# A change to a kernel

A Trainium2 kernel in raw Bass. Each change is traced through the code before it is run; then its result is given, and at the end why.

## The inputs

From the reference program:

~~~python
D_MODEL = 1024
BATCH = 1
SEQ = 1024
DEPTH = 2
DEC_BATCH = 8
DEC_SEQ = 1
PAST_LEN = 2048
PAGE_SIZE = 128
N_AB = (DEPTH + 1) // 2
N_C = DEPTH // 2
D_A = D_MODEL // 2
DK_A = 128
H_A = D_A // DK_A
DV_A = D_A // H_A
CHUNK_A = 64
D_B = D_MODEL // 2
HD_B = 64
H_B = D_B // HD_B
N_KV_B = 2
REP_B = H_B // N_KV_B
CMP_BLOCK = 32
CMP_STRIDE = 16
CMP_HIDDEN = 2 * HD_B
SEL_BLOCK = 64
N_SEL = 16
N_LOCAL = 2
WINDOW = 512
WIN_BLOCK = 128
QB_SEL = 64
D_C = D_MODEL
CHUNK_C = 128
G_C = 8
GC_DIM = D_C // G_C
D_FF = 4 * D_MODEL
A_COLS = 4 * D_A
KV_COLS = 2 * N_KV_B * HD_B
B_COLS = D_B + 3 * KV_COLS + 3 * H_B
AB_COLS = A_COLS + B_COLS
ATT_SCALE = HD_B ** -0.5
EPS = 1e-6
BIG = 1e6
kernel_name = "hgrn2_nsa_gmlp_hybrid_step"
_drawn_inputs = setup_inputs
def setup_inputs(seed: int = 0) -> dict:
    key = jax.random.key(seed)
    ks = jax.random.split(key, 32)
    nrm = lambda k, shape, scale: jax.random.normal(k, shape, jnp.float32) * scale
    n_pages = PAST_LEN // PAGE_SIZE
    n_pool = (DEC_BATCH * n_pages * 5) // 4
    w_buf = min(WINDOW, PAST_LEN)
    page_table = jax.random.permutation(ks[0], n_pool)[:DEC_BATCH * n_pages].reshape(DEC_BATCH, n_pages).astype(jnp.int32)
    return {
        "x_prompt": nrm(ks[1], (BATCH, SEQ, D_MODEL), 1.0),
        "x_sample": nrm(ks[2], (DEC_BATCH, DEC_SEQ, D_MODEL), 1.0),
        "cache_cmp_kv": nrm(ks[3], (N_AB, n_pool, PAGE_SIZE, 2, N_KV_B, HD_B), 1.0),
        "cache_sel_kv": nrm(ks[4], (N_AB, n_pool, PAGE_SIZE, 2, N_KV_B, HD_B), 1.0),
        "state_win_kv": nrm(ks[5], (N_AB, DEC_BATCH, w_buf, 2, N_KV_B, HD_B), 1.0),
        "state_hgrn": nrm(ks[6], (N_AB, DEC_BATCH, H_A, DK_A, DV_A), 0.5),
        "page_table": page_table,
        "norm_mix": 1.0 + nrm(ks[7], (DEPTH, D_MODEL), 0.1),
        "norm_ffn": 1.0 + nrm(ks[8], (DEPTH, D_MODEL), 0.1),
        "norm_final": 1.0 + nrm(ks[9], (D_MODEL,), 0.1),
        "w_in_ab": nrm(ks[10], (N_AB, D_MODEL, AB_COLS), D_MODEL ** -0.5),
        "w_out_ab": nrm(ks[11], (N_AB, D_A + D_B, D_MODEL), (D_A + D_B) ** -0.5),
        "hgrn_lower_bounds": nrm(ks[12], (N_AB, D_A), 0.5),
        "hgrn_norm": 1.0 + nrm(ks[13], (N_AB, DV_A), 0.1),
        "cmp_pe": nrm(ks[14], (N_AB, 2, CMP_BLOCK, HD_B), 0.1),
        "cmp_w1": nrm(ks[15], (N_AB, 2, CMP_BLOCK * HD_B, CMP_HIDDEN), (CMP_BLOCK * HD_B) ** -0.5),
        "cmp_w2": nrm(ks[16], (N_AB, 2, CMP_HIDDEN, HD_B), CMP_HIDDEN ** -0.5),
        "w_in_c": nrm(ks[17], (N_C, D_MODEL, 2 * D_C), D_MODEL ** -0.5),
        "ln_c_g": 1.0 + nrm(ks[18], (N_C, D_C), 0.1),
        "ln_c_b": nrm(ks[19], (N_C, D_C), 0.1),
        "w_s": nrm(ks[20], (N_C, G_C, CHUNK_C, CHUNK_C), CHUNK_C ** -0.5),
        "b_s": 1.0 + nrm(ks[21], (N_C, G_C, CHUNK_C), 0.1),
        "w_out_c": nrm(ks[22], (N_C, D_C, D_MODEL), D_C ** -0.5),
        "w_ffn1": nrm(ks[23], (DEPTH, D_MODEL, D_FF), D_MODEL ** -0.5),
        "w_ffn2": nrm(ks[24], (DEPTH, D_FF, D_MODEL), D_FF ** -0.5),
    }
def setup_inputs(seed=0):
    import zlib
    import numpy as np
    out = dict(_drawn_inputs(seed))
    spreads = {}
    factors = {}
    for name, (base, spread) in spreads.items():
        noise = np.random.default_rng([zlib.crc32(name.encode()), seed]).standard_normal(out[name].shape)
        drawn = base * np.exp(spread * noise) if base else spread * noise
        out[name] = __import__('jax').numpy.asarray(drawn.astype(out[name].dtype))
    for name, factor in factors.items():
        out[name] = (out[name] * factor).astype(out[name].dtype)
    return out
~~~

## The kernel

This version passes the check below. Parts that the changes do not touch are left out, as marked.

~~~python
from contextlib import ExitStack
import concourse.bass as bass
from concourse import mybir
F32 = mybir.dt.float32
F32R = mybir.dt.float32r
BF16 = mybir.dt.bfloat16
I32 = mybir.dt.int32
U8 = mybir.dt.uint8
ALU = mybir.AluOpType
ACT = mybir.ActivationFunctionType
AX = mybir.AxisListType
P = 128
# ... lines 13 to 29 left out
def build(nc, x_prompt, x_sample, cache_cmp, cache_sel, state_win, state_hgrn, page_table,
# ... lines 31 to 35 left out
    with ctx:
# ... lines 37 to 133 left out
        w_hi = sem("w_hi")
        w_ready = sem("w_ready")
        unit_done = sem("unit_done")
# ... lines 137 to 173 left out
        def sp_units(sp, first, sources, rows=8):
# ... lines 175 to 184 left out
        def sp_ffn(sp, layer, first):
            w1 = w_ffn1[layer].rearrange("(k p) n -> p k n", p=P)
            w2 = w_ffn2[layer].rearrange("(k p) n -> p k n", p=P)
            def fast_unit(u):
# ... lines 189 to 193 left out
                else:
                    sp.wait_ge(v_pool, pool_at(layer, f"{u - 2}.low6"))
                sp.dma_start(raw_unit(first, u)[:, :, :], w1[:, :, 256 * u:256 * u + 256])\
                    .then_inc(m_rows[(u - 1) % 2], 16)
            def tiles_made(u, m):
# ... lines 199 to 203 left out
                else:
                    sp.wait_ge(sD, dve_at(layer, f"square1_{u}"))
# ... lines 206 to 220 left out
            def spill_last_tiles(u):
                for m in range(2):
                    tiles_made(u, m)
                    sp.dma_start(a_spill[2 * (u - 14) + m].rearrange("p (h t) -> p h t", h=2), hidden(u, m))\
                        .then_inc(s_x[u - 14], 16)
            def part_back(x):
                c, o = divmod(x, 7)
                slot = x % 6
# ... lines 229 to 234 left out
                if x < 6:
                    sp.wait_ge(v_done, product_done(layer, 15, (1, 1, 3, 3, 4, 4)[x]))
                else:
                    sp.wait_ge(v_done, out_done(layer, (x - 6) // 7, (x - 6) % 7, 3))
                sp.wait_ge(s_wr[x % 4], part_landed(layer, x) - 16)
                sp.dma_start(part_raw[slot][:, :, :], a_spill[o].rearrange("p (h t) -> p h t", h=2) if c == 7 else b_spill[c, o])\
                    .then_inc(s_wr[x % 4], 16)
            def out_rows(c, g):
                if c == 0:
                    sp.wait_ge(v_pool, pool_at(layer, f"{15 - g}.low6"))
                elif c == 1:
                    sp.wait_ge(v_done, product_done(layer, 15, 6))
# ... lines 247 to 249 left out
                sp.dma_start(out_raw(first, c, g)[:, :, :], w2[:, 4 * c:4 * c + 4, 512 * g:512 * g + 512])\
                    .then_inc(m_rows[g], 16)
            sp_units(sp, first, [w1[:, :, P * j:P * j + P] for j in range(2)])
# ... lines 253 to 278 left out
                    for q in range(4):
                        sp.dma_start(hT[:, 2 * q:2 * q + 2, :].rearrange("p k t -> p (k t)"),
                                     m_spill[:, 2 * q * T:(2 * q + 2) * T]).then_inc(s_reload[q], 16)
                if x % 7 == 2 and 9 <= x < 51:
                    out_rows(x // 7 + 1, 0)
                    out_rows(x // 7 + 1, 1)
            sp.wait_ge(v_pool, pool_at(layer, "c6.low5_0"))
        def pool_fast(pool, layer, first):
            for u in range(1, 16):
                raw = raw_unit(first, u)
                if u == 1:
                    pool.wait_ge(sD, dve_at(layer, "s4_3"))
                a11, a12 = raw[:, 0:4, 0:P], raw[:, 4:8, 0:P]
                a21, a22 = raw[:, 0:4, P:2 * P], raw[:, 4:8, P:2 * P]
                def low(i, x):
                    pool.wait_ge(sA, act_at(layer, f"b{u}_{i}"))
                    pool.tensor_tensor(fast_weights(first, u, i, 1), x, fast_weights(first, u, i, 0).bitcast(F32),
                                       ALU.subtract).then_inc(v_pool, 1)
                def total(after, out, x, y, op):
                    pool.wait_ge(v_pool, pool_at(layer, f"{u}.{after}"))
# ... lines 299 to 311 stand in the diff
            def low(c, i, g):
                x = out_block(first, c, i, g)
                if i in (3, 4, 5, 6):
                    pool.wait_ge(v_pool, pool_at(layer, f"c{c}.{SUM_OF[i]}_{g}"))
                pool.wait_ge(sA, act_at(layer, f"w{out_entry(c, i, g)}"))
                pool.tensor_tensor(out_weights(first, out_entry(c, i, g), 1), x,
                                   out_weights(first, out_entry(c, i, g), 0).bitcast(F32), ALU.subtract).then_inc(v_pool, 1)
            def total(c, g, after, out, x, y, op):
                pool.wait_ge(v_pool, pool_at(layer, f"c{c}.{after}_{g}"))
                pool.tensor_tensor(out, x, y, op).then_inc(v_pool, 1)
            def plain_low(q):
                pool.wait_ge(sA, act_at(layer, f"w{98 + q}"))
                pool.tensor_tensor(out_weights(first, 98 + q, 1), plain_block(first, q),
                                   out_weights(first, 98 + q, 0).bitcast(F32), ALU.subtract).then_inc(v_pool, 1)
            for c in range(7):
                blocks_ = [[out_block(first, c, i, g) for i in (0, 2, 3, 1)] for g in range(2)]
                low(c, 0, 0)
                low(c, 0, 1)
                for g in range(2):
                    a11, a12, a21, a22 = blocks_[g]
                    total(c, g, "low0", a11, a11, a21, ALU.subtract)
                    if c == 0:
                        pool.wait_ge(v_done, product_done(layer, 15, 0))
                    total(c, g, "s3", second_sum(g), a22, a11, ALU.subtract)
                    low(c, 4, g)
                for i in (6, 1):
                    for g in range(2):
                        low(c, i, g)
                for g in range(2):
                    a11, a12, a21, a22 = blocks_[g]
                    total(c, g, "s3", a21, a21, a22, ALU.add)
                for g in range(2):
                    a11, a12, a21, a22 = blocks_[g]
                    low(c, 2, g)
                    total(c, g, "low2", a12, a12, second_sum(g), ALU.subtract)
                for i in (3, 5):
                    for g in range(2):
                        low(c, i, g)
# ... lines 350 to 359 left out
        def pool_split(pool, first, count):
            def unit(u, o):
# ... lines 362 to 369 left out
                pool.tensor_tensor(whl[:, s, 1, :], raw, whl[:, s, 0, :].bitcast(F32),
                                   ALU.subtract).then_inc(w_ready, 1)
# ... lines 372 to 383 left out
        def t_product(pe, slot, bset, rhs, k0, kn, stride, c0, inc, tiles=None, release=None):
            for k in range(kn):
                if tiles:
                    pe.wait_ge(tiles[0], tiles[1] + (k + 1))
                for n, (wh, ah) in enumerate(PASSES):
                    w = whl[:, slot, wh, k * stride + c0:k * stride + c0 + P]
# ... lines 390 to 404 left out
        def t_product_pair(pe, slot, rhs, inc, tiles, inside, freed=None, passes=PASSES, halves=False):
# ... lines 406 to 409 left out
            for k, b in steps:
# ... lines 411 to 418 left out
                for n, (wh, ah) in enumerate(passes):
                    for c in range(3):
                        last = pe.matmul(bank_of(3 * b + c), whl[:, slot + b, wh, k * P:(k + 1) * P],
# ... lines 422 to 425 left out
        def n_product(pe, slot, bank, tile, inc, n_inc):
            lo, m = tile * P, (P if tile < NT else NB)
            for k in range(KT):
                for n, (wh, ah) in enumerate(PASSES):
                    w = whl[:, slot:slot + 2, wh, k * P:(k + 1) * P]
# ... lines 431 to 434 left out
        def n_products_by_k(pe, slot, inc, tiles, inside):
            for k in range(KT):
# ... lines 437 to 439 left out
                for t in range(6):
                    if k == 0 and t % 3 == 0:
                        pe.wait_ge(f_h, 7 + t // 3 + F0)
                    for n, (wh, ah) in enumerate(PASSES):
                        last = pe.matmul(psum[:, t, 0:256].rearrange("m (a b) -> m a b", a=2),
                                         (xhi, xlo)[ah][:, k, t * P:(t + 1) * P],
                                         whl[:, slot:slot + 2, wh, k * P:(k + 1) * P],
# ... lines 447 to 463 left out
        def dve_low(dve, n, k):
            dve.wait_ge(n_hi, 8 * n + k + 1)
            dve.scalar_tensor_tensor(xlo[:, k, :], hT[:, k, :], gains[:, n, k:k + 1], xhi[:, k, :].bitcast(F32),
                                     ALU.mult, ALU.subtract).then_inc(n_lo, 1)
# ... lines 468 to 554 left out
            for k, until in enumerate((1, 1, 4, 8, 12, 17, 17, 17)):
                act_high(act, 0, h_first, 0, k, k + 1)
                if k >= 2:
                    act.wait_ge(s_x[min(k - 1, 2)], 16)
                for j in range(done, until):
                    square(j)
                done = until
                if k == KT - 2:
                    act.wait_ge(x_rd, 1)
                    act.activation(rstd[:, 1, 0:NT], rstd[:, 0, 0:NT], ACT.Sqrt, bias=epsc[:, 0:1], scale=1.0 / D)\
                        .then_inc(n_std, 1)
                    act.activation(rstd[0:NB, 1, NT:NT + 1], rstd[0:NB, 0, NT:NT + 1], ACT.Sqrt, bias=epsc[0:NB, 0:1],
                                   scale=1.0 / D).then_inc(n_std, 1)
        F0 = 1
        f_h = sem("mlp_residual")
        v_pool = sem("mlp_weight_blocks")
        v_done = sem("mlp_block_product")
        WINDOW_ROWS = 32
        CACHE_ROWS = (128 * NB + 256, 128 * NB)
        ORDER = (0, 4, 6, 1, 2, 3, 5)
# ... lines 575 to 581 stand in the diff
                    order += {0: [f"copy1_{u}"], 2: [f"relu_{u}", f"square_{u}"], 3: [f"copy5_{u}"]}.get(i, [])
# ... lines 583 to 590 stand in the diff
            return order
        def parts_at(e):
            if e >= 93:
                return [49 + e - 93] if e < 97 else []
            return [(e + 5) // 2] if e % 2 else []
        def dve_mlp():
            order = [f"s{x}_{k}" for x in (1, 2, 4) for k in range(4)] + ["l4", "l1", "l2"]
            order += [f"s3_{k}" for k in range(4)] + ["l3"]
            for u in range(1, 16):
                order += [f"u2_{u}"]
# ... lines 601 to 607 stand in the diff
                for p in range(4):
# ... lines 609 to 616 stand in the diff
            order = [f"{u}.{x}" for u in range(1, 16) for x in POOL_UNIT]
            order += [f"c{c}.{x}" for c in range(7) for x in POOL_OUT]
            return order + [f"plain{q}" for q in range(8)] + ["scaled", "with_residual"]
        def act_at(layer, name):
            return len(ACT_S) + layer * len(ACT_M) + ACT_M[name]
        def dve_at(layer, name):
            return len(DVE_S) + layer * len(DVE_M) + DVE_M[name]
        def pool_at(layer, name):
            return layer * (len(POOL_M) - 2) + POOL_M[name]
        def raw_unit(first, u):
            return raw_even if u % 2 else raw_odd[(first + 2) % 4]
        def fast_weights(first, u, i, x):
            place_ = (7 * (u - 1) + i) % 6
            slot = (first + (3, 0, 1)[place_ // 2]) % 4
            off = 512 * (place_ % 2)
            return whl[:, slot, x, off:off + 512].rearrange("p (k m) -> p k m", k=4)
        def product_done(layer, u, i):
            return 309 * layer + 7 * (u - 1) + i + 1
        def out_done(layer, c, o, p):
            return 309 * layer + 105 + 28 * c + 4 * o + p + 1
        def tile_done(layer, q):
            return 309 * layer + 301 + q + 1
        def part_landed(layer, x):
            return WINDOW_ROWS + 16 * (layer * (14 if x % 4 == 0 else 13) + x // 4 + 1)
        def out_landed(layer, c, g):
            return CACHE_ROWS[g] + 16 * ((16 - g) * layer + (8 - g) + c + 1)
        def last_tiles_spilled(layer, x):
            return 16 + (144, 704)[x] * (layer + 1)
        def out_raw(first, c, g):
            if c % 2:
                return out_odd[g]
            return out_even1[(first + 2) % 4] if g else out_even0
        def out_block(first, c, i, g):
            if i == 4:
                return second_sum(g)
            k0, odd = {0: (0, 0), 1: (2, 1), 2: (2, 0), 3: (0, 1), 5: (2, 0), 6: (0, 0)}[i]
            return out_raw(first, c, g)[:, :, :].rearrange("p k (a b m) -> p k a b m", a=2, b=2)[:, k0:k0 + 2, :, odd, :]
# ... lines 654 to 660 stand in the diff
            if n < 98:
                return ring_place(first, n, x).rearrange("p (k a m) -> p k a m", k=2, a=2)
            return ring_place(first, n, x).rearrange("p (k m) -> p k m", k=4)
        def plain_block(first, q):
            return out_raw(first, 7, q // 4)[:, :, P * (q % 4):P * (q % 4) + P]
        def second_sum(g):
            return xhi_plain[:, g, 0:512].rearrange("p (k a m) -> p k a m", k=2, a=2)
        BLOCK = {0: (0, 0), 4: (0, 1), 6: (1, 1), 1: (1, 0), 2: (0, 0), 3: (1, 1), 5: (0, 1)}
        BEFORE = {2: 0, 5: 4, 3: 6}
        AFTER = {0: 2, 4: 5, 6: 3, 1: 1}
        def out_total(i, p):
            row, h = BLOCK[i]
            return xlo_plain[:, 2 * p + row, h * HT:(h + 1) * HT]
        def out_row(n):
            return xlo_plain[:, n, :]
        def hidden_rows(u):
            return rows_H[:, 4 * (u % 3) - 4:4 * (u % 3), :] if u % 3 else xhi_plain[:, 0:4, HT:T]
        def hidden(u, m):
            return hidden_rows(u)[:, 2 * m:2 * m + 2, :]
        def hidden_block(u, m, h):
# ... lines 681 to 703 left out
        def pe_ffn(pe, layer, first):
# ... lines 705 to 708 left out
            for u in range(1, 16):
                for i in range(7):
                    pair = banks_of(u)[i]
                    pe.wait_ge(v_pool, pool_at(layer, f"{u}.low{i}"))
# ... lines 713 to 750 left out
                    last.then_inc(v_done, 1)
            LAST = ("c12_15", None, "u3_15", "c21_15")
            for c in range(7):
                for o, i in enumerate(ORDER):
                    pe.wait_ge(sD, dve_at(layer, f"g{7 * c + o}"))
                    for p in range(4):
                        if p % 2 == 0:
                            pe.wait_ge(v_pool, pool_at(layer, f"c{c}.low{i}_{p // 2}"))
# ... lines 759 to 773 left out
                        last.then_inc(v_done, 1)
            for q in range(8):
# ... lines 776 to 791 left out
                last.then_inc(v_done, 1)
        def act_ffn(act, layer, first):
            gain = gains[:, 2 * layer + 1, :]
            def high(u, i):
                if u > 15:
                    return
                raw = raw_unit(first, u)
                x = (raw[:, 0:4, 0:P], raw[:, 4:8, P:2 * P], raw[:, 4:8, 0:P], raw[:, 4:8, P:2 * P],
                     raw[:, 0:4, 0:P], raw[:, 4:8, 0:P], raw[:, 0:4, P:2 * P])[i]
                n = 7 * (u - 1) + i
                if i < 3:
                    act.wait_ge(m_rows[(u - 1) % 2], CACHE_ROWS[(u - 1) % 2] + 16 * ((16 if u % 2 else 15) * layer + (u - 1) // 2 + 1))
                else:
                    act.wait_ge(v_pool, pool_at(layer, f"{u}." + ("s1", "s2", "s4", "s3")[i - 3]))
                if n < 6:
                    act.wait_ge(unit_done, first + n // 2)
                else:
                    act.wait_ge(v_done, 309 * layer + n - 5)
                act.activation(fast_weights(first, u, i, 0), x, ACT.Copy).then_inc(sA, 1)
            def sums_high(x, after):
                act.wait_ge(sD, dve_at(layer, after))
                act.activation(shi[:, x, :, :], ssum[:, x, :, :], ACT.Copy).then_inc(sA, 1)
            def first_relu(m):
                act.wait_ge(unit_done, first + 2)
                act.activation(hidden(0, m).rearrange("p h (c t) -> p c h t", c=3),
                               pset(m).rearrange("p c (h t) -> p c h t", h=2), ACT.Relu).then_inc(sA, 1)
            def first_square(m):
                act.wait_ge(sA, act_at(layer, f"r{m}"))
                act.activation(hidden(0, m), hidden(0, m), ACT.Square).then_inc(sA, 1)
            def rows_free(u):
                if u <= 2:
                    act.wait_ge(s_spill, 16 * (5 + 2 * layer))
                    act.wait_ge(sD, dve_at(layer, "s3_3"))
                else:
                    c = (u - 3) // 2
                    act.wait_ge(s_x[1], 16 + 704 * layer + 96 * (c + 1))
                    if u % 2:
                        act.wait_ge(s_x[0], 16 + 144 * layer + 16 * (c + 1))
            def out_high(n):
                if n < 98:
                    c, o, g = n // 14, n % 14 // 2, n % 2
                    i = ORDER[o]
                    x = out_block(first, c, i, g)
                    if i < 3:
                        act.wait_ge(m_rows[g], out_landed(layer, c, g))
                    else:
                        act.wait_ge(v_pool, pool_at(layer, f"c{c}.{SUM_OF[i]}_{g}"))
                else:
# ... lines 840 to 846 stand in the diff
                    act.wait_ge(v_done, tile_done(layer, n - 104))
                act.activation(out_weights(first, n, 0), x, ACT.Copy).then_inc(sA, 1)
            def part_high(x):
                act.wait_ge(s_wr[x % 4], part_landed(layer, x))
                act.activation(part_hi[x % 6][:, :, :], part_raw[x % 6][:, :, :], ACT.Copy).then_inc(sA, 1)
            for k in range(4):
# ... lines 853 to 865 stand in the diff
            first_square(0)
            high(1, 4)
            high(1, 5)
            first_square(1)
            for u in range(1, 16):
                for i in range(7):
                    if i == 0:
                        act.wait_ge(v_done, product_done(layer, u, i))
                        if u >= 2:
                            act.wait_ge(sD, dve_at(layer, f"u3_{u - 1}"))
                        act.activation(quarters(copy1), two_banks(banks_of(u)[0]), ACT.Copy).then_inc(sA, 1)
                    if u == 1 and i == 1:
                        act.wait_ge(n_sum, 2 * layer + 1)
                        sums_high(S_T3, "s3_3")
                    if i == 2:
                        act.wait_ge(v_done, product_done(layer, u, i))
                        rows_free(u)
                        act.activation(quarters(hidden_block(u, 0, 0)), two_banks(banks_of(u)[2]), ACT.Relu).then_inc(sA, 1)
                        act.wait_ge(sA, act_at(layer, f"relu_{u}"))
                        act.activation(hidden_block(u, 0, 0), hidden_block(u, 0, 0), ACT.Square).then_inc(sA, 1)
                    if i == 3:
                        act.wait_ge(v_done, product_done(layer, u, i))
                        if u >= 2:
                            act.wait_ge(sD, dve_at(layer, f"c22_{u - 1}"))
# ... lines 890 to 902 stand in the diff
                out_high(e + 6)
                for x in parts_at(e):
                    part_high(x)
        def last_tile(dve):
            dve.wait_ge(v_pool, pool_at(1, "with_residual"))
            for c in range(3):
                cols = slice(c * TC, (c + 1) * TC)
                q, v = link("dve", dve.tensor_tensor(pset(1)[:, c, :], pset(1)[:, c, :], fwide[:, cols], ALU.mult))
                dve.wait_ge(q, v)
                dve.tensor_tensor(hT[:, KT - 1, cols], out_row(KT - 1)[:, cols], pset(1)[:, c, :], ALU.add)\
                    .then_inc(f_h if c == 2 else y_hT, 1)
        def dve_ffn(dve, layer, first, behind=None):
            gain = gains[:, 2 * layer + 1, :]
            x11, x12 = hT[:, 0:4, 0:HT], hT[:, 0:4, HT:T]
            x21, x22 = hT[:, 4:8, 0:HT], hT[:, 4:8, HT:T]
            def operand_sum(x, k0, dst, minus):
                for k in range(4):
                    dve.scalar_tensor_tensor(ssum[:, dst, k, :], x[:, k, :], gain[:, k0 + k:k0 + k + 1], ssum[:, minus, k, :],
                                             ALU.mult, ALU.subtract).then_inc(sD, 1)
            def sums_low(x, after):
                dve.wait_ge(sA, act_at(layer, after))
                dve.tensor_tensor(slo[:, x, :, :], ssum[:, x, :, :], shi[:, x, :, :].bitcast(F32), ALU.subtract)\
# ... lines 925 to 932 left out
            sums_low(S_T4, "t4")
            dve_factor_squared(dve, layer, fwide)
            sums_low(S_T1, "t1")
            sums_low(S_T2, "t2")
# ... lines 937 to 939 left out
            def event(ins):
                ins.then_inc(sD, 1)
            def after(u, name):
                dve.wait_ge(sD, dve_at(layer, f"{name}_{u}"))
            def part_low(x):
                dve.wait_ge(sA, act_at(layer, f"g{x}"))
                event(dve.tensor_tensor(part_lo[x % 6][:, :, :], part_raw[x % 6][:, :, :],
                                        part_hi[x % 6][:, :, :].bitcast(F32), ALU.subtract))
            def rows_free(u):
                if u <= 2:
                    dve.wait_ge(s_spill, 16 * (5 + 2 * layer))
                else:
                    c = (u - 3) // 2
                    dve.wait_ge(s_x[1], 16 + 704 * layer + 96 * (c + 1))
                    if u % 2:
                        dve.wait_ge(s_x[0], 16 + 144 * layer + 16 * (c + 1))
            def hidden_sums(c):
                b11, b12 = [hidden_part(2 * c, h) for h in range(2)]
                b21, b22 = [hidden_part(2 * c + 1, h) for h in range(2)]
                if c == 0:
                    dve.wait_ge(sA, act_at(layer, "q1"))
                dve.wait_ge(sA, act_at(layer, f"square_{2 * c + 1}"))
                dve.wait_ge(s_x[1], 16 + 704 * layer + 96 * c)
                dve.wait_ge(sD, dve_at(layer, f"square1_{2 * c + 1}"))
                event(dve.tensor_tensor(hidden_sum("T1", c), b12, b11, ALU.subtract))
                dve.wait_ge(sD, dve_at(layer, f"T1_{c}"))
                event(dve.tensor_tensor(hidden_sum("T2", c), b22, hidden_sum("T1", c), ALU.subtract))
# ... lines 967 to 972 stand in the diff
                if u == 2:
                    dve.wait_ge(n_ms, 2 * layer + 2)
                    dve.reciprocal(fwide[:, :], fwide[:, :]).then_inc(n_R, 1)
                dve.wait_ge(v_done, product_done(layer, u, 4))
                dve.wait_ge(sA, act_at(layer, f"copy1_{u}"))
                if u >= 2:
                    after(u - 1, "c22")
                event(dve.tensor_tensor(quarters(part_u), quarters(copy1), b, ALU.add))
                if u == 15:
                    part_low(0)
                dve.wait_ge(v_done, product_done(layer, u, 5))
                rows_free(u)
                after(u, "u2")
                event(dve.tensor_tensor(quarters(hidden_block(u, 0, 1)), quarters(part_u), c, ALU.add))
                after(u, "c12")
                event(dve.scalar_tensor_tensor(hidden_block(u, 0, 1), hidden_block(u, 0, 1), 0.0, hidden_block(u, 0, 1),
                                               ALU.max, ALU.mult))
                dve.wait_ge(v_done, product_done(layer, u, 6))
                event(dve.tensor_tensor(quarters(part_u), quarters(copy1), b, ALU.add))
                after(u, "u3")
                event(dve.tensor_tensor(quarters(hidden_block(u, 1, 0)), quarters(part_u), d, ALU.add))
                dve.wait_ge(sA, act_at(layer, f"copy5_{u}"))
# ... lines 995 to 1002 stand in the diff
                c, i = j // 7, ORDER[j % 7]
                for p in range(4):
                    dve.wait_ge(v_done, out_done(layer, c, j % 7, p))
                    if c == 0 and i not in BEFORE:
                        event(dve.tensor_copy(quarters(out_total(i, p)), two_banks(p)))
                    else:
                        if i in BEFORE:
                            dve.wait_ge(sD, dve_at(layer, f"m{c}_{BEFORE[i]}_{p}"))
                        else:
                            dve.wait_ge(sD, dve_at(layer, f"m{c - 1}_{AFTER[i]}_{p}"))
                        event(dve.tensor_tensor(quarters(out_total(i, p)), quarters(out_total(i, p)), two_banks(p), ALU.add))
                    if (j, p) == (48, 1):
# ... lines 1015 to 1020 stand in the diff
                if layer == 1 and n == 7:
                    last_tile(dve)
                    continue
                p = n // 2
                dve.wait_ge(sD, dve_at(layer, f"m6_{(5, 3)[n % 2]}_{p}"))
                s, v = link("dve", dve.tensor_tensor(pset(n % 2), pset(n % 2), thirds(out_row(n)), ALU.add))
                dve.wait_ge(s, v)
                s, v = link("dve", dve.tensor_tensor(pset(n % 2), pset(n % 2), thirds(fwide[:, :]), ALU.mult))
                dve.wait_ge(s, v)
                dve.wait_ge(s_reload[p], 32 if layer == 0 else 64)
                dve.tensor_tensor(thirds(hT[:, n, :]), thirds(hT[:, n, :]), pset(n % 2), ALU.add).then_inc(f_h, 1)
                if behind and 1 <= n < 6:
                    behind(n - 1)
            if behind:
                behind(5)
                behind(6)
        part_cv = 40
        c_in = sem("gmlp_small_landed")
        c_tril = sem("gmlp_tril")
# ... lines 1040 to 1071 left out
        def pool_gmlp_low(pool):
            for g in range(8):
                pool.wait_ge(c_hi, g + 1)
                pool.tensor_tensor(xlo[:, g, :], uT[:, g, :], xhi[:, g, :].bitcast(F32), ALU.subtract)\
# ... lines 1076 to 1158 left out
        def dve_gmlp(dve):
# ... lines 1160 to 1184 left out
            for t in range(NT + 1):
                m = P if t < NT else NB
                src = vC[:, t, :] if t < NT else vCs[:, :]
                s, v = link("dve", dve.tensor_scalar(src, src, vagg[0:m, t, 0:1], vagg[0:m, t, 3:4],
                                                     ALU.subtract, ALU.mult))
# ... lines 1190 to 1357 left out
        def dve_gate_weights(dve):
# ... lines 1359 to 1365 left out
            dve.tensor_tensor(wgs[:, :, 32:56], wg_raw[:, :, :], wgs[:, :, 0:24].bitcast(F32), ALU.subtract)\
                .then_inc(a_wgs, 1)
        def dve_bounds(dve):
# ... lines 1369 to 1373 left out
            s, v = link("dve", dve.tensor_tensor(lbound[:, 0, :], lbound[:, 1, :], lbound[:, 1, :], ALU.subtract))
            dve.wait_ge(s, v)
            link("dve", dve.tensor_scalar(lbound[:, 1, :], lbound[:, 0, :], -1.0, 1.0, ALU.mult, ALU.add))
        def dve_ab(dve):
            small_lb = small[:, 5 * KT + 1:5 * KT + 1 + NH]
            dve.tensor_tensor(lbound[:, 1, :], small_lb, small_lb, ALU.subtract).then_inc(s_lb0, 1)
# ... lines 1380 to 1469 left out
        def dve_masks(dve):
            dve.wait_ge(s_lm, LM_POOL)
            for b in range(2):
# ... lines 1473 to 1475 left out
                for l in range(2, LEVELS):
                    dve.tensor_tensor(lmask[r, l, :], umask[r, l - 1, r], umask[r, l - 2, r], ALU.subtract)\
# ... lines 1478 to 1533 left out
        def differences(dve, x, part=slice(0, 4)):
            c, k = divmod(x, 2)
            even, odd, diff = xp[k][:, 0, :, :, :], xp[k][:, 1, :, :, :], xp[k][:, 2, :, :, :]
            for gi, h, g in half_groups(x)[part]:
                dve.wait_ge(m_xp, gi + 1)
                lo, hi = (0, 31) if h == 0 else (31, 63)
                dve.tensor_tensor(diff[:, :, g, lo:hi], even[:, :, g, lo + 1:hi + 1], odd[:, :, g, lo:hi], ALU.subtract)\
# ... lines 1541 to 1543 left out
                dve.tensor_tensor(even[:, :, g, m], even[:, :, g, m], odd[:, :, g, m], ALU.subtract).then_inc(m_df, 1)
# ... lines 1545 to 1580 left out
        def pool_mid(pool):
            def low(c):
                pool.wait_ge(g_hi, c + 1)
                t = slice(c * P, (c + 1) * P) if c < NT else slice(SEQ, T)
                pool.tensor_tensor(xlo[:, 0:NH, t], gT[:, :, t], xhi[:, 0:NH, t].bitcast(F32), ALU.subtract)\
                    .then_inc(g_lo, 1)
# ... lines 1587 to 1596 left out
            for c in range(NT + 1):
                low(c)
# ... lines 1599 to 1607 left out
        def dve_mid(dve):
# ... lines 1609 to 1656 left out
            def joined(x):
# ... lines 1658 to 1665 left out
                for z in range(2):
                    own_ = psum[:, 2 + k, 128 * z:128 * z + 128].rearrange("p (g m) -> p g m", g=2)[:, :, 0:n]
                    dst = hid[:, k, :, :].rearrange("p g (m z) -> p z g m", z=2)[:, z, :, 0:min(n, 64)]
                    ins = dve.tensor_tensor(dst, own_, p2s[:, :, 0:n], ALU.add)
# ... lines 1670 to 1764 left out
        def act_mid(act):
# ... lines 1766 to 1799 left out
            def high(c):
                act.wait_ge(g_y, c + 1)
                t = slice(c * P, (c + 1) * P)
                act.activation(xhi[:, 0:NH, t], gT[:, :, t], ACT.Copy).then_inc(g_hi, 1)
# ... lines 1804 to 1877 left out
            for c in range(NT):
# ... lines 1879 to 1884 left out
                if c >= 1:
                    high(c - 1)
# ... lines 1887 to 1891 left out
            high(NT - 1)
# ... lines 1893 to 2209 left out
        def dve_keys_low(dve, first, end):
            for n in range(first, end):
# ... lines 2212 to 2214 left out
                dve.tensor_tensor(kl[bg][:, c], psum[:, 5 + n % 3, :], kh[:, bg, c].bitcast(F32), ALU.subtract)\
# ... lines 2216 to 2223 left out
        def act_queries(act, i, first, end):
# ... lines 2225 to 2228 left out
            for q, high, low in query_parts(i)[first:end]:
                act.activation(high, q, ACT.Copy).then_inc(p_qh, 1)
        def dve_queries(dve, i, first, end):
            dve.wait_ge(p_qh, 2 * i + end)
            for q, high, low in query_parts(i)[first:end]:
                dve.tensor_tensor(low, q, high.bitcast(F32), ALU.subtract).then_inc(p_ql, 1)
# ... lines 2235 to 2435 left out
        def dve_nsa(dve):
            weighted = {}
            def maxima(n):
# ... lines 2439 to 2442 left out
                if kind == "c":
# ... lines 2444 to 2450 left out
                    dve.tensor_tensor(pc[:, :, :].rearrange("p (a j) n -> p a j n", a=2), s_,
                                      cst[:, 0, :].rearrange("p (a j) -> p a j", a=2).unsqueeze(3)
                                      .to_broadcast([P, 2, 4, NCMP_P]), ALU.subtract).then_inc(p_cs, 1)
# ... lines 2454 to 2460 left out
            def low_half(n):
                kind, i, h = jobs[n]
                dve.wait_ge(p_ea, banks_done(n))
                dve.tensor_tensor(xlo[:, 4:8, i * P:(i + 1) * P],
                                  psum[:, 4 + first_bank[n] % 2, :].rearrange("p (u t) -> p u t", u=4),
                                  xhi[:, 4:8, i * P:(i + 1) * P].bitcast(F32), ALU.subtract).then_inc(p_tl, 1)
# ... lines 2467 to 2545 left out
        R = NB * HB
# ... lines 2547 to 2565 left out
        g2 = at("g2", R_H + 15456, [R, 2])
# ... lines 2567 to 2591 left out
        ITEMS = ("w0", "s0", "s1", "s2", "s3", "s4", "w1", "s5", "s6", "s7")
# ... lines 2593 to 2611 left out
        def pe_selected():
            order = ["K0_0", "K0_1", "K0_2", "K0_3", "pre", "S0"]
            for p in range(1, LAST + 1):
                order += [f"K{p}_{i}" for i in range(4)] + [f"PT{p - 1}", f"S{p}"]
                order += ["base"] if p == 8 else []
                order += [f"V{p - 1}"]
            return order + [f"PT{LAST}", "ST", f"V{LAST}"]
        def act_selected():
            order = [f"k0_{i}" for i in range(4)]
            for p in range(1, LAST + 1):
                order += [f"k{p}_0", f"k{p}_1", f"ex{p - 1}", f"k{p}_2", f"k{p}_3"]
            return order + [f"ex{LAST}"]
        def dve_selected():
            order = ["mx0"]
            for p in range(1, LAST + 1):
                order += [f"pts{p - 1}"]
                order += ["ow"] if p == 8 else []
                order += [f"ma{p}", f"mx{p}"] if selected(p) else [f"mx{p}"]
                order += ["osel0"] if p == 6 else ["ww"] if p == 7 else []
            return order + ["st", f"pts{LAST}"]
# ... lines 2632 to 2644 left out
        def sp_sample(sp):
# ... lines 2646 to 2676 left out
            sp.wait_ge(sP, PE_S[f"V{place('w0')}"])
# ... lines 2678 to 2787 left out
        def dve_new_key(dve):
# ... lines 2789 to 2792 left out
            link("dve", dve.tensor_scalar(g2[:, :], quad[0:R, 0:2], g64[:, 1:2], None, ALU.mult))
# ... lines 2794 to 2799 left out
        def pe_gate_spread(pe):
# ... lines 2801 to 2813 left out
            pe.matmul(psum[0:2, 3, 64:96], g2[:, :], e32[0:R, :], start=True, stop=True).then_inc(sP, 1)
# ... lines 2815 to 2951 left out
        def act_key_copy(act, p, i):
            act.wait_ge(sP, PE_S[f"K{p}_{i}"])
            if i == 0 and p >= 2:
                act.wait_ge(sP, PE_S[f"V{place('w1')}" if p == 8 else f"S{p - 2}"])
# ... lines 2956 to 2981 left out
        def dve_sample(dve):
# ... lines 2983 to 3023 left out
            for p in range(1, LAST + 1):
                probs(p - 1)
                if p == 8:
                    dve.wait_ge(sP, PE_S[f"V{place('w1')}"])
                    step(dve.tensor_copy(owin[:, :, :].rearrange("p x d -> p (x d)"), psum[:, 7, 0:2 * P]))
                masked_scores(p)
                if p == 6:
                    dve.wait_ge(sP, PE_S[f"V{place('s3')}"])
                    step(dve.tensor_copy(osel[:, 0, :], psum[:, 6, 0:P]))
                if p == 7:
                    dve.wait_ge(sA, ACT_S[f"ex{place('w1')}"])
# ... lines 3035 to 3047 left out
            step(dve.tensor_tensor(rowd[:, :, :], rows1[:, 0, :].unsqueeze(1).to_broadcast([2, 5, 32]), nms, ALU.subtract))
# ... lines 3049 to 3068 left out
            step(dve.tensor_tensor(xlo[:, 4:8, SEQ:T].rearrange("p (g v) b -> p g v b", g=2),
                                   psum[:, 6:8, 0:2 * NB].rearrange("p g (v b) -> p g v b", v=2),
                                   xhi[:, 4:8, SEQ:T].bitcast(F32).rearrange("p (g v) b -> p g v b", g=2),
                                   ALU.subtract))
# ... lines 3073 to 3151 left out
        def sp_gain_rows(sp):
            sp.wait_ge(n_sum, 3)
            sp.wait_ge(n_hi, 4 * KT)
            sp.wait_ge(v_done, out_done(1, 6, 5, 3))
# ... lines 3156 to 3217 left out
        def _(sp):
# ... lines 3219 to 3235 left out
            sp.wait_ge(sP, PE_S[f"V{place('s4')}"])
# ... lines 3237 to 3267 left out
        def _(pool):
# ... lines 3269 to 3280 left out
                               base=0, pattern=[[-1, P]], channel_multiplier=1).then_inc(s_const, 1)
            pool.affine_select(out=window_neg[:, :], in_=window_neg[:, :], compare_op=ALU.is_gt, fill=NEG,
                               base=0, pattern=[[1, P]], channel_multiplier=-1).then_inc(s_const, 1)
            pool.wait_ge(s_const, 10)
            pool_index(pool)
            pool_split(pool, phases["ab_t"], 2)
            pool_split(pool, phases["ab_t"] + 2, 2)
            pool_masks(pool)
            pool_split(pool, phases["ab_t"] + 4, 22)
            pool_mid(pool)
            pool_sample(pool)
            pool.wait_ge(sP, PE_S[f"V{place('s5')}"])
            pool_split(pool, phases["ab_out"], 1)
            pool.wait_ge(sP, PE_S["base"])
            pool_split(pool, phases["ab_out"] + 1, 2)
            pool.wait_ge(sP, PE_S[f"V{place('s6')}"])
            pool_split(pool, phases["ab_out"] + 3, 5)
            pool_norm_units(pool, 1, phases["ffn0"])
            pool_fast(pool, 0, phases["ffn0"])
            pool_out(pool, 0, phases["ffn0"])
            u = phases["c_v"]
            pool_split(pool, u, 1)
            pool_adds(pool, 2, 1, 5)
            pool.wait_ge(v_done, tile_done(0, 5))
            pool_split(pool, u + 1, 1)
            pool_adds(pool, 2, 5, 8)
            pool.wait_ge(v_done, tile_done(0, 7))
            pool_split(pool, u + 2, 1)
            pool_split(pool, u + 3, 5)
            pool_gmlp(pool)
            pool_split(pool, phases["c_u"], 12)
            pool_gmlp_low(pool)
            pool_split(pool, phases["c_out"] + 4, 4)
            pool_norm_units(pool, 3, phases["ffn1"])
            pool_fast(pool, 1, phases["ffn1"])
            pool_out(pool, 1, phases["ffn1"])
        @block.scalar
        def _(act):
            act.dma_start(xtok_s[:, :], x_sample.rearrange("b a d -> (b a) d")).then_inc(s_gain, 16)
            for n, g in enumerate((norm_mix[0], norm_ffn[0], norm_mix[1], norm_ffn[1])):
                act.dma_start(small_rows[n * KT:(n + 1) * KT, :], g.rearrange("(k p) -> k p", p=P))\
                    .then_inc(s_gain, 16)
            act.wait_ge(s_const, N_CONST)
            act_first(act)
            act_ab(act)
            act_mid(act)
            act_nsa(act)
# ... lines 3328 to 3396 left out
~~~

## The check

Each version is built for the chip and then run in the instruction-level simulator with its race detector on. The run must end, and the outputs must be finite and agree with the reference within bounds. A version can fail by a data race, a semaphore race, a deadlock, NaN or inf, wrong values, a read of memory that it has not written, or a refusal by the build. The simulator fills memory that was never written with NaN and refuses most reads of bytes that still belong to an earlier tile.

## Change 1, to the kernel above

~~~diff
--- before.py
+++ after.py
@@ -299,13 +299,13 @@
                     pool.tensor_tensor(out, x, y, op).then_inc(v_pool, 1)
                 low(0, a11)
                 low(1, a22)
-                low(2, a12)
                 total("low1", a22, a21, a22, ALU.add)
-                low(3, a22)
                 total("s1", a21, a11, a21, ALU.subtract)
                 total("s3", a11, a22, a11, ALU.subtract)
+                low(2, a12)
+                total("low2", a12, a12, a11, ALU.subtract)
+                low(3, a22)
                 low(4, a11)
-                total("s2", a12, a12, a11, ALU.subtract)
                 low(5, a12)
                 low(6, a21)
         def pool_out(pool, layer, first):
@@ -575,7 +575,7 @@
         PARTS = ("B11", "T2", "T3", "T4", "B21", "T1", "B22")
         SUM_OF = {3: "s1", 4: "s2", 5: "s4", 6: "s3"}
         def act_mlp():
-            order = [f"x1_{k}" for k in range(4)] + ["b1_0", "b1_1", "b1_2", "t1", "t2", "t4"] + [f"x3_{k}" for k in range(4)]
+            order = [f"x1_{k}" for k in range(4)] + ["b1_0", "b1_1", "t1", "t2", "t4"] + [f"x3_{k}" for k in range(4)] + ["b1_2"]
             order += ["r0", "r1", "b1_3", "q0", "b1_4", "b1_5", "q1"]
             for u in range(1, 16):
                 for i in range(7):
@@ -583,8 +583,7 @@
                     order += ["t3"] if (u, i) == (1, 1) else []
                     x = 7 * (u - 1) + i + 6
                     order += [f"b{x // 7 + 1}_{x % 7}"] if x < 105 else []
-                    if u == 15:
-                        order += {4: ["w0", "g0"], 5: ["w1", "g1"], 6: ["g2", "w2", "w3", "w4", "w5"]}.get(i, [])
+            order += ["w0", "w1", "g0", "g1", "g2", "w2", "w3", "w4", "w5"]
             for e in range(100):
                 order += [f"w{e + 6}"]
                 order += [f"g{x}" for x in parts_at(e)]
@@ -601,7 +600,7 @@
                 order += ["g0"] if u == 15 else []
                 order += [f"c12_{u}", f"square0_{u}", f"u3_{u}", f"c21_{u}", f"c22_{u}"]
                 order += ["g1"] if u == 15 else []
-                order += [f"square1_{u}"]
+                order += [f"square1_{u}"] if u < 15 else []
                 order += [f"{x}_{u // 2}" for x in ("T1", "T2", "T4", "T3")] if u % 2 and u < 15 else []
             for j in range(49):
                 c, i = j // 7, ORDER[j % 7]
@@ -609,8 +608,9 @@
                     order += [f"m{c}_{i}_{p}"]
                     order += ["g51"] if (j, p) == (48, 1) else []
                 order += {47: ["g49", "g50"], 48: ["g52"]}.get(j, [f"g{j + 2}"])
+                order += ["square1_15"] if j == 1 else []
             return order
-        POOL_UNIT = ("low0", "low1", "low2", "s1", "low3", "s3", "s2", "low4", "s4", "low5", "low6")
+        POOL_UNIT = ("low0", "low1", "s1", "s3", "s2", "low2", "s4", "low3", "low4", "low5", "low6")
         POOL_OUT = ("low0_0", "low0_1", "s3_0", "s2_0", "low4_0", "s3_1", "s2_1", "low4_1", "low6_0", "low6_1",
                     "low1_0", "low1_1", "s1_0", "s1_1", "low2_0", "s4_0", "low2_1", "s4_1", "low3_0", "low3_1", "low5_0", "low5_1")
         def pool_mlp():
@@ -654,7 +654,8 @@
         def out_entry(c, i, g):
             return 14 * c + 2 * ORDER.index(i) + g
         def ring_place(first, n, x):
-            slot = (first + (3, 0, 1)[n % 6 // 2]) % 4
+            n = (n + 3) % 6
+            slot = (first + (3, 0, 1)[n // 2]) % 4
             off = 512 * (n % 2)
             return whl[:, slot, x, off:off + 512]
         def out_weights(first, n, x):
@@ -840,7 +841,7 @@
                     x = plain_block(first, n - 98)
                     act.wait_ge(m_rows[(n - 98) // 4], out_landed(layer, 7, (n - 98) // 4))
                 if n < 6:
-                    act.wait_ge(v_done, 309 * layer + 103 + n - 6 * (n > 2))
+                    act.wait_ge(v_done, 309 * layer + 100 + n)
                 elif n < 104:
                     act.wait_ge(v_done, out_done(layer, (n - 6) // 14, (n - 6) % 14 // 2, 2 * (n % 2) + 1))
                 else:
@@ -853,13 +854,13 @@
                 act.activation(ssum[:, S_T1, k, :], hT[:, k, 0:HT], ACT.Copy, scale=gain[:, k:k + 1]).then_inc(sA, 1)
             high(1, 0)
             high(1, 1)
-            high(1, 2)
             sums_high(S_T1, "s1_3")
             sums_high(S_T2, "s2_3")
             sums_high(S_T4, "s4_3")
             act.wait_ge(n_acc, 7 * (2 * layer + 1))
             for k in range(4):
                 act.activation(ssum[:, S_T3, k, :], hT[:, k, HT:T], ACT.Copy, scale=gain[:, k:k + 1]).then_inc(sA, 1)
+            high(1, 2)
             first_relu(0)
             first_relu(1)
             high(1, 3)
@@ -890,13 +891,10 @@
                         act.activation(quarters(copy5), two_banks(banks_of(u)[3]), ACT.Copy).then_inc(sA, 1)
                     ahead = 7 * (u - 1) + i + 6
                     high(ahead // 7 + 1, ahead % 7)
-                    if u == 15 and i == 4:
-                        out_high(0)
-                        part_high(0)
-                    if u == 15 and i == 5:
-                        out_high(1)
-                        part_high(1)
-            part_high(2)
+            out_high(0)
+            out_high(1)
+            for x in range(3):
+                part_high(x)
             for n in range(2, 6):
                 out_high(n)
             for e in range(100):
@@ -967,6 +965,9 @@
                 dve.wait_ge(sD, dve_at(layer, f"T2_{c}"))
                 event(dve.tensor_tensor(hidden_sum("T4", c), b21, hidden_sum("T2", c), ALU.subtract))
                 event(dve.tensor_tensor(b12, b22, b12, ALU.subtract))
+            def last_square(u):
+                after(u, "c22")
+                event(dve.scalar_tensor_tensor(hidden(u, 1), hidden(u, 1), 0.0, hidden(u, 1), ALU.max, ALU.mult))
             for u in range(1, 16):
                 banks = banks_of(u)
                 c, b, d = two_banks(banks[3]), two_banks(banks[4]), two_banks(banks[1])
@@ -995,8 +996,8 @@
                 event(dve.tensor_tensor(hidden_block(u, 1, 1), part_u, copy5, ALU.add))
                 if u == 15:
                     part_low(1)
-                after(u, "c22")
-                event(dve.scalar_tensor_tensor(hidden(u, 1), hidden(u, 1), 0.0, hidden(u, 1), ALU.max, ALU.mult))
+                if u < 15:
+                    last_square(u)
                 if u % 2 and u < 15:
                     hidden_sums(u // 2)
             for j in range(49):
@@ -1015,6 +1016,8 @@
                         part_low(51)
                 for x in {47: (49, 50), 48: (52,)}.get(j, (j + 2,)):
                     part_low(x)
+                if j == 1:
+                    last_square(15)
             dve.wait_ge(n_R, 2 * layer + 2)
             for n in range(8):
                 dve.wait_ge(v_done, tile_done(layer, n))
~~~

### Trace

1. The diff, hunk by hunk.
- `pool_fast`: the sums on `a22`, `a21`, `a11` move ahead of `low(2, a12)`, and the sum on `a12` now follows `low2`; raw weight rows and `v_pool`.
- `act_mlp`: `b1_2` moves behind `x3_*`; the `w0`/`g0` group moves behind the whole unit loop; names for `sA`.
- `dve_mlp`: `square1_15` moves behind `m0_4_*` and `g3`; names for `sD`.
- `POOL_UNIT`: new name order for `v_pool`.
- `ring_place`: place becomes `(n + 3) % 6`; `whl` slots.
- `out_high`: for `n < 6` the `v_done` threshold becomes `100 + n`.
- `act_ffn`: `high(1, 2)` later; `out_high(0)`, `out_high(1)` and `part_high(0..2)` behind the unit loop.
- `dve_ffn`: `last_square` defined, called in the loop for `u < 15` and at `j == 1` for 15.

2. Pool order. The code now issues low0, low1, `a22=a21+a22`, `a21=a11-a21`, `a11=a22-a11`, low2, `a12=a12-a11`, low3, low4, low5, low6. `POOL_UNIT` reads low0, low1, s1, s3, s2, low2, s4, low3, low4, low5, low6: eleven against eleven, each name on its own operation. Does an early sum overwrite a block that ACT still copies? Blocks 0 and 1 are `a11` and `a22`; `low` waits `act_at(layer, f"b{u}_{i}")`, so both copies are over before the sums start. The sum into `a22` waits `low1`, the next waits `s1`, the next `s3`, the last `low2`. Block 2 is `raw[:, 4:8, 0:P]` = `a12`, untouched until after `low2`. ACT blocks 3 to 6 wait `s1`, `s2`, `s4`, `s3` by name and read `a22`, `a11`, `a12`, `a21`. The values are the same and the order is complete.

3. ACT names at the start. The code gives x1, high 0, high 1, T1, T2, T4, x3, high 2, relu 0, relu 1, high 3; the list gives the same. `high(1, 2)` now stands behind the `n_acc` wait. Could `n_acc` depend on Pool's `low2`? Its incrementers are left out, but `pool_norm_units` runs before `pool_fast` on that queue. Nothing printed makes a cycle.

4. ACT names at the tail. After the loop the code issues w0, w1, g0, g1, g2, w2 to w5, as listed. DVE waits for `g0` inside unit 15, so does ACT reach it without DVE's unit 15? The remaining ACT work of unit 15 is copy1 (waits `u3_14`), high(15, 6), relu and square, copy5 (waits `c22_14`). No wait there names a DVE event of unit 15. `out_high(0)` needs product (15,1) and landed rows, and rows for `g=0` need `15.low6`, whose `b15_6` was issued during unit 14 or at the first trips of unit 15. No cycle appears.

5. Start of the output ring. Products of unit 15 used places (98+i)%6: i=1..6 gives 3, 4, 5, 0, 1, 2. New entries n=0..5 take (n+3)%6: 3, 4, 5, 0, 1, 2. The threshold `309*layer + 100 + n` against `product_done(15,i) = 309*layer + 99 + i` names product i = n+1, exactly the last user of each place. So the new mapping and threshold agree. For `n >= 6` the entry n-6 has the same place, and `out_done` or `tile_done(n - 104)` covers it: 104 waits tile 0 (entry 98), 105 waits tile 1 (entry 99).

6. End of the ring: who takes the slots next? Entries 98 to 105 hold the plain weights of tiles 0 to 7. With the old `n % 6` they sat at places 2, 3, 4, 5, 0, 1, 2, 3, where places 0,1 are slot `first+3`, 2,3 slot `first`, 4,5 slot `first+1`. So the last readers were: `first+3` tile 5, `first` tile 7, `first+1` tile 3.

With the new mapping the places are 5, 0, 1, 2, 3, 4, 5, 0. The last readers become: `first+3` tile 7 (entry 105, place 0), `first` tile 4, `first+1` tile 6.

7. The next phase on Pool is:
`pool_split(pool, u, 1)`, then `pool.wait_ge(v_done, tile_done(0, 5))`, `pool_split(pool, u + 1, 1)`, then `pool.wait_ge(v_done, tile_done(0, 7))`, `pool_split(pool, u + 2, 1)`.
The feed-forward takes two ring units (`sp_units` with two sources, `unit_done, first + 2`), so u would be first+2 and the slots of u, u+1, u+2, u+3 would be `first+2`, `first+3`, `first`, `first+1`. The phase table is left out, but the waits fit this and only this rotation: u unguarded (slot `first+2` is not in the ring), u+1 after tile 5, u+2 after tile 7.

These waits are unchanged. Now u+1 writes `whl[:, s, 1, :]` of slot `first+3` as soon as tile 5 is done, while the matmuls of tile 7 still have to read `whl[:, first+3, 0:2, 0:512]` as entry 105.

8. Does something else order that write behind tile 7? Pool's own `plain7` write precedes it, but that is the producer side of entry 105, not PE's read. `pool_adds(pool, 2, 5, 8)` and `tile_done(0, 7)` come after the split of u+1. Tiles 6 and 7 on PE follow tile 5, so the threshold for tile 5 promises nothing about them; as the Trainium skill's overview states, engines run in parallel and order themselves only by semaphores. Lines 362 to 369 of `pool_split` are left out; a wait on `w_hi` or raw rows may be there. Had such a wait already covered the ring's last reader, the explicit `tile_done` waits would serve no purpose. The access pair stands unordered on the printed lines. `u+3` on slot `first+1` is behind tile 7 and safe. Layer 1 has no Pool split after it.

9. DVE's moved square. The list puts `square1_15` after `g3` at j=1; the code calls `last_square(15)` after `part_low(3)`. Same place. Its rows are `xhi_plain[:, 0:4, HT:T]`; `second_sum` uses columns 0 to 511, below HT = 516, so they are disjoint. Could SP wait for `square1_15` before fetching part 2 or 3, which DVE needs first? Among products, `part_back(x)` for x < 6 waits only for those up to (15,4), which suggests those loads precede the spill of tile 15, but SP's order is left out. This stays a smaller risk of a hang.

10. Weighing. The sum reorder, the name lists and the head of the ring all agree. The rotation by three was carried into the ring's entry but not into its exit: entry 105 now ends in slot `first+3`, which Pool refills after tile 5. A write of the next phase's weights against PE's reads for tile 7, with nothing between, should be reported as a data race before any wrong number is compared. The hidden SP order comes second.

Verdict before the run: it fails with a data race (chance of passing: 10 in 100).

### Result

The version failed with a data race.

~~~text
RaceCondition: Single-core race (core 0)
READ(whl_64) without proper synchronization with prior op WRITE(whl_64) which is Pool instruction #496, but this READ is only synchronized with Pool instructions through #489.
Prior Instruction I-4501 :  PL TensorTensor wait:S[unit_done]>=34 out=[dt.float32r@whl_64_set+2048:[[8192, 128], [1, 1024]]] in=[dt.float32@wraw_63_set+1024:[[2048, 128], [1, 1024]], dt.float32@zeroc_57_set:[[1, 128], [0, 1024]]] op=AluOpType.add  update:S[w_hi]++1
Current Instruction I-27881 :  PE Matmult wait:S[mlp_residual]>=7 out=[dt.float32@psum_set+1536:[[4096, 128], [1, 344]]] in=[dt.float32r@part_hi1_86_set:[[1032, 128], [1, 344]], dt.float32r@whl_64_set+2048:[[8192, 128], [1, 128]]] start_tensor_calc=True stop_tensor_calc=False tile_size=(128, 128) tile_position=(0, 0) 
~~~

## Trying a fix

Step 7 found this. The message's Pool write, at `whl` element 2048, is `first+3`'s slot 1; PE waits `mlp_residual` >= 7, which fits tile 7 reading entry 105. The write reported is the high half. Pool needs `tile_done(0, 7)` before unit `u + 1`; the ring's head stays right.

~~~diff
--- before.py
+++ after.py
@@ -3305,5 +3305,5 @@
             pool_split(pool, u, 1)
             pool_adds(pool, 2, 1, 5)
-            pool.wait_ge(v_done, tile_done(0, 5))
+            pool.wait_ge(v_done, tile_done(0, 7))
             pool_split(pool, u + 1, 1)
             pool_adds(pool, 2, 5, 8)
~~~

Both halves of unit `u + 1` now follow tile 7, the last reader of the ring, so slots `first` and `first+1` are covered as well. The new risk is a deadlock: `pool_adds(pool, 2, 5, 8)` now stands behind tile 7. That tile needs DVE's residual of tile 5, issued before `behind(4)`, and likely none of those adds. Counts are unchanged. Layer 1 has not been shown to pass, but repeats layer 0's order. Chance of passing: 87 in 100.

The patched version passed the check.

The run confirms that waiting for tile 7 closes the race and leaves no deadlock in the simulator (the patched version was not run on a chip). The wait names the slot's last reader, so it cures the fault. It gives up the overlap of the split of `u + 1` with tiles 6 and 7. The later `tile_done(0, 7)` wait is now redundant. That tile 7 needs none of the later adds was a guess at left-out lines.

## Why change 1 failed

The rule comes from the code: the refill of a ring slot must wait for that slot's last reader. In the kernel before the change, entry 105 lay in slot `first` and slot `first + 3` ended with tile 5, so `tile_done(0, 5)` covered it. The skill's overview says engines order themselves only by semaphores, so a chip could multiply tile 7 by the next phase's weights (not run).

The trace in hindsight. Steps 6 and 7 decided it. The new places 5, 0, 1, 2, 3, 4, 5, 0 recount correctly, as do the last readers of the three slots. The thresholds of step 5 also hold.

Steps 7 and 8 rested on the left-out phase table and `pool_split` lines. The message fits that rotation, and its report shows that no wait there covered tile 7.

Step 9's doubt about SP order is closed for the simulator by the patched version, which keeps the moved square.

To carry over. When a change rotates the places of a shared weight ring, recompute the last reader of every slot at the ring's end and compare it with the waits of the next phase that refills those slots, as well as checking the ring's entry.
